# Double-buffering the convolved SSM channels in xs, with a new scratch output for the gated-norm squares and an earlier weight split on the last group

A Trainium2 kernel in raw Bass, reviewed for correctness before it was run.

## The reference

~~~python
import math
import jax, jax.numpy as jnp
from jax import lax
import numpy as np
D_MODEL = 1024
BATCH = 1
SEQ = 256
DEPTH = 2
CHUNK = 64
N_MIXERS = 3
ROPE_THETA = 500000.0
EPS = 1e-6
NEG = -1e30
SWA_HEADS = 16
SWA_KV_HEADS = 2
SWA_HEAD_DIM = 64
SWA_WINDOW = 128
SWA_WINDOW_CHUNKS = SWA_WINDOW // CHUNK
SWA_ROT_DIM = SWA_HEAD_DIM // 4
SWA_QKV_DIM = (SWA_HEADS + 2 * SWA_KV_HEADS) * SWA_HEAD_DIM
SSM_D_INNER = 2 * D_MODEL
SSM_HEAD_DIM = 64
SSM_HEADS = SSM_D_INNER // SSM_HEAD_DIM
SSM_GROUPS = 8
SSM_STATE = 128
SSM_CONV = 4
SSM_BLOCK = CHUNK
SSM_CONV_DIM = SSM_D_INNER + 2 * SSM_GROUPS * SSM_STATE
SSM_IN_DIM = SSM_D_INNER + SSM_CONV_DIM + SSM_HEADS
MLA_HEADS = 16
MLA_Q_RANK = 768
MLA_KV_RANK = 256
MLA_NOPE_DIM = 64
MLA_ROPE_DIM = 32
MLA_V_DIM = 64
MLA_Q_BLOCK = 128
MLA_DOWN_DIM = MLA_Q_RANK + MLA_KV_RANK + MLA_ROPE_DIM
D_FF = 3584
N_EXPERTS = 8
TOP_K = 2
kernel_name = 'hybrid_swa_ssd_mla_moe_trunk'
def rmsnorm(x, g):
    xf = x.astype(jnp.float32)
    y = xf * lax.rsqrt(jnp.mean(xf * xf, axis=-1, keepdims=True) + EPS)
    return (y * g.astype(jnp.float32)).astype(x.dtype)
def rope_tables(positions, rot_dim):
    inv_freq = ROPE_THETA ** (-jnp.arange(0, rot_dim, 2, dtype=jnp.float32) / rot_dim)
    ang = positions.astype(jnp.float32)[..., None] * inv_freq
    return jnp.cos(ang), jnp.sin(ang)
def _apply_rope(t, cos, sin):
    tf = t.astype(jnp.float32)
    t1, t2 = jnp.split(tf, 2, axis=-1)
    c = cos[:, :, None, :]
    s = sin[:, :, None, :]
    return jnp.concatenate([t1 * c - t2 * s, t2 * c + t1 * s], axis=-1).astype(t.dtype)
def _partial_rope(t, cos, sin):
    return jnp.concatenate([_apply_rope(t[..., :SWA_ROT_DIM], cos, sin), t[..., SWA_ROT_DIM:]], axis=-1)
def _band_chunks(t, n_back):
    n_chunks = t.shape[1]
    tp = jnp.pad(t, [(0, 0), (n_back, 0)] + [(0, 0)] * (t.ndim - 2))
    return jnp.concatenate([tp[:, j:j + n_chunks] for j in range(n_back + 1)], axis=2)
def swa_sink_attention(h, cos, sin, w_qkv, b_qkv, sinks, w_o):
    bsz, seq, _ = h.shape
    n_chunks = seq // CHUNK
    grp = SWA_HEADS // SWA_KV_HEADS
    n_back = SWA_WINDOW_CHUNKS - 1
    qkv = h @ w_qkv + b_qkv
    q, k, v = jnp.split(qkv, [SWA_HEADS * SWA_HEAD_DIM, (SWA_HEADS + SWA_KV_HEADS) * SWA_HEAD_DIM], axis=-1)
    q = _partial_rope(q.reshape(bsz, seq, SWA_HEADS, SWA_HEAD_DIM), cos, sin)
    k = _partial_rope(k.reshape(bsz, seq, SWA_KV_HEADS, SWA_HEAD_DIM), cos, sin)
    q = q.reshape(bsz, n_chunks, CHUNK, SWA_KV_HEADS, grp, SWA_HEAD_DIM)
    k = _band_chunks(k.reshape(bsz, n_chunks, CHUNK, SWA_KV_HEADS, SWA_HEAD_DIM), n_back)
    v = _band_chunks(v.reshape(bsz, n_chunks, CHUNK, SWA_KV_HEADS, SWA_HEAD_DIM), n_back)
    s = jnp.einsum('bcqkgd,bcskd->bckgqs', q, k, preferred_element_type=jnp.float32) * (SWA_HEAD_DIM ** -0.5)
    key_chunk = jnp.arange(n_chunks)[:, None] - n_back + jnp.arange(n_back + 1)[None, :]
    valid = jnp.repeat(key_chunk >= 0, CHUNK, axis=1)
    s = jnp.where(valid[None, :, None, None, None, :], s, NEG)
    sink = sinks.astype(jnp.float32).reshape(1, 1, SWA_KV_HEADS, grp, 1, 1)
    m = jnp.maximum(jnp.max(s, axis=-1, keepdims=True), sink)
    p = jnp.exp(s - m)
    p = p / (jnp.sum(p, axis=-1, keepdims=True) + jnp.exp(sink - m))
    o = jnp.einsum('bckgqs,bcskd->bcqkgd', p.astype(v.dtype), v)
    return o.reshape(bsz, seq, SWA_HEADS * SWA_HEAD_DIM) @ w_o
def _causal_dwconv(u, w, b):
    y = lax.conv_general_dilated(u, w[:, None, :].astype(u.dtype), window_strides=(1,), padding=[(SSM_CONV - 1, 0)], dimension_numbers=('NWC', 'WIO', 'NWC'), feature_group_count=u.shape[-1])
    return y + b
def _ssd_scan(x, dt, a, bm, cm):
    bsz, seq, grp, rep, hp = x.shape
    n_chunks = seq // SSM_BLOCK
    blk = SSM_BLOCK
    def to_chunks(t):
        return jnp.moveaxis(t.reshape(bsz, n_chunks, blk, *t.shape[2:]), 1, 0)
    causal = jnp.tril(jnp.ones((blk, blk), dtype=bool))
    def step(state, inp):
        xk, dtk, bk, ck = inp
        xf = xk.astype(jnp.float32)
        bf = bk.astype(jnp.float32)
        cf = ck.astype(jnp.float32)
        acum = jnp.cumsum(dtk * a, axis=1)
        seg = acum[:, :, None] - acum[:, None, :]
        decay = jnp.exp(jnp.where(causal[None, :, :, None, None], seg, -jnp.inf))
        cb = jnp.einsum('btgn,bsgn->btsg', cf, bf)
        xdt = xf * dtk[..., None]
        y_diag = jnp.einsum('btsgr,bsgrp->btgrp', cb[..., None] * decay, xdt)
        y_off = jnp.einsum('btgn,bgrpn->btgrp', cf, state) * jnp.exp(acum)[..., None]
        last = acum[:, -1]
        w_s = jnp.exp(last[:, None] - acum)
        new_state = state * jnp.exp(last)[..., None, None] + jnp.einsum('bsgn,bsgr,bsgrp->bgrpn', bf, w_s, xdt)
        return new_state, (y_diag + y_off).astype(xk.dtype)
    state0 = jnp.zeros((bsz, grp, rep, hp, bm.shape[-1]), jnp.float32)
    _, y = lax.scan(step, state0, (to_chunks(x), to_chunks(dt), to_chunks(bm), to_chunks(cm)))
    return jnp.moveaxis(y, 0, 1).reshape(x.shape)
def mamba2_ssd(h, w_in, conv_w, conv_b, dt_bias, a_log, d_skip, norm_g, w_out):
    bsz, seq, _ = h.shape
    rep = SSM_HEADS // SSM_GROUPS
    zxbcdt = h @ w_in
    z, xbc, dt = jnp.split(zxbcdt, [SSM_D_INNER, SSM_D_INNER + SSM_CONV_DIM], axis=-1)
    xbc = jax.nn.silu(_causal_dwconv(xbc, conv_w, conv_b))
    xs, bm, cm = jnp.split(xbc, [SSM_D_INNER, SSM_D_INNER + SSM_GROUPS * SSM_STATE], axis=-1)
    xs = xs.reshape(bsz, seq, SSM_GROUPS, rep, SSM_HEAD_DIM)
    bm = bm.reshape(bsz, seq, SSM_GROUPS, SSM_STATE)
    cm = cm.reshape(bsz, seq, SSM_GROUPS, SSM_STATE)
    dt = jax.nn.softplus(dt.astype(jnp.float32) + dt_bias.astype(jnp.float32)).reshape(bsz, seq, SSM_GROUPS, rep)
    a = -jnp.exp(a_log.astype(jnp.float32)).reshape(SSM_GROUPS, rep)
    y = _ssd_scan(xs, dt, a, bm, cm)
    y = y + xs * d_skip.reshape(SSM_GROUPS, rep)[..., None].astype(xs.dtype)
    y = y.reshape(bsz, seq, SSM_D_INNER)
    y = rmsnorm(y * jax.nn.silu(z), norm_g)
    return y @ w_out
def mla_attention(h, cos, sin, w_down, q_norm, kv_norm, w_uq, w_ukv, w_o):
    bsz, seq, _ = h.shape
    lat = h @ w_down
    c_q, c_kv, k_rope = jnp.split(lat, [MLA_Q_RANK, MLA_Q_RANK + MLA_KV_RANK], axis=-1)
    q = (rmsnorm(c_q, q_norm) @ w_uq).reshape(bsz, seq, MLA_HEADS, MLA_NOPE_DIM + MLA_ROPE_DIM)
    q_nope, q_rope = jnp.split(q, [MLA_NOPE_DIM], axis=-1)
    q_rope = _apply_rope(q_rope, cos, sin)
    kv = (rmsnorm(c_kv, kv_norm) @ w_ukv).reshape(bsz, seq, MLA_HEADS, MLA_NOPE_DIM + MLA_V_DIM)
    k_nope, v = jnp.split(kv, [MLA_NOPE_DIM], axis=-1)
    k_rope = _apply_rope(k_rope[:, :, None, :], cos, sin)[:, :, 0, :]
    scale = (MLA_NOPE_DIM + MLA_ROPE_DIM) ** -0.5
    n_blocks = seq // MLA_Q_BLOCK
    key_chunk = jnp.arange(seq) // CHUNK
    def to_blocks(t):
        return jnp.moveaxis(t.reshape(bsz, n_blocks, MLA_Q_BLOCK, *t.shape[2:]), 1, 0)
    def attend(args):
        qn, qr, idx = args
        q_chunk = (idx * MLA_Q_BLOCK + jnp.arange(MLA_Q_BLOCK)) // CHUNK
        s = (jnp.einsum('bqhd,bkhd->bhqk', qn, k_nope, preferred_element_type=jnp.float32) + jnp.einsum('bqhr,bkr->bhqk', qr, k_rope, preferred_element_type=jnp.float32)) * scale
        s = jnp.where(key_chunk[None, :] <= q_chunk[:, None], s, NEG)
        p = jax.nn.softmax(s, axis=-1)
        return jnp.einsum('bhqk,bkhd->bqhd', p.astype(v.dtype), v)
    o = lax.map(attend, (to_blocks(q_nope), to_blocks(q_rope), jnp.arange(n_blocks)))
    o = jnp.moveaxis(o, 0, 1).reshape(bsz, seq, MLA_HEADS * MLA_V_DIM)
    return o @ w_o
def swiglu(h, w_gu, w_down):
    g, u = jnp.split(h @ w_gu, 2, axis=-1)
    return (jax.nn.silu(g) * u) @ w_down
def moe_swiglu(h, w_router, w_gu, w_down):
    logits = (h @ w_router).astype(jnp.float32)
    top_v, top_i = lax.top_k(logits, TOP_K)
    gates = jax.nn.softmax(top_v, axis=-1)
    combine = jnp.sum(jax.nn.one_hot(top_i, N_EXPERTS, dtype=jnp.float32) * gates[..., None], axis=-2)
    combine = combine.astype(h.dtype)
    out = jnp.zeros_like(h)
    for e in range(N_EXPERTS):
        out = out + combine[..., e:e + 1] * swiglu(h, w_gu[e], w_down[e])
    return out
def setup_inputs(seed: int = 0) -> dict:
    key = jax.random.key(seed)
    ks = iter(jax.random.split(key, 48))
    def nrm(shape, fan_in):
        return jax.random.normal(next(ks), shape, jnp.float32) * (fan_in ** -0.5)
    def gain(shape):
        return 1.0 + 0.02 * jax.random.normal(next(ks), shape, jnp.float32)
    def small(shape, scale):
        return scale * jax.random.normal(next(ks), shape, jnp.float32)
    n_a = len(range(0, DEPTH, N_MIXERS))
    n_b = len(range(1, DEPTH, N_MIXERS))
    n_c = len(range(2, DEPTH, N_MIXERS))
    n_dense = len(range(0, DEPTH, 2))
    n_moe = len(range(1, DEPTH, 2))
    x = jax.random.normal(next(ks), (BATCH, SEQ, D_MODEL), jnp.float32)
    offset = jax.random.randint(next(ks), (BATCH, 1), 0, 1 << 16, dtype=jnp.int32)
    positions = offset + jnp.arange(SEQ, dtype=jnp.int32)[None, :]
    dt0 = jnp.exp(jax.random.uniform(next(ks), (n_b, SSM_HEADS), jnp.float32, minval=math.log(1e-3), maxval=math.log(1e-1)))
    ssm_dt_bias = dt0 + jnp.log(-jnp.expm1(-dt0))
    ssm_a_log = jnp.log(jax.random.uniform(next(ks), (n_b, SSM_HEADS), jnp.float32, minval=1.0, maxval=16.0))
    return {
        'x': x,
        'positions': positions,
        'ln_mix': gain((DEPTH, D_MODEL)),
        'ln_ffn': gain((DEPTH, D_MODEL)),
        'ln_final': gain((D_MODEL,)),
        'swa_w_qkv': nrm((n_a, D_MODEL, SWA_QKV_DIM), D_MODEL),
        'swa_b_qkv': small((n_a, SWA_QKV_DIM), 0.01),
        'swa_sinks': small((n_a, SWA_HEADS), 0.5),
        'swa_w_o': nrm((n_a, SWA_HEADS * SWA_HEAD_DIM, D_MODEL), SWA_HEADS * SWA_HEAD_DIM),
        'ssm_w_in': nrm((n_b, D_MODEL, SSM_IN_DIM), D_MODEL),
        'ssm_conv_w': nrm((n_b, SSM_CONV, SSM_CONV_DIM), SSM_CONV),
        'ssm_conv_b': small((n_b, SSM_CONV_DIM), 0.01),
        'ssm_dt_bias': ssm_dt_bias,
        'ssm_a_log': ssm_a_log,
        'ssm_d': gain((n_b, SSM_HEADS)),
        'ssm_norm': gain((n_b, SSM_D_INNER)),
        'ssm_w_out': nrm((n_b, SSM_D_INNER, D_MODEL), SSM_D_INNER),
        'mla_w_down': nrm((n_c, D_MODEL, MLA_DOWN_DIM), D_MODEL),
        'mla_q_norm': gain((n_c, MLA_Q_RANK)),
        'mla_kv_norm': gain((n_c, MLA_KV_RANK)),
        'mla_w_uq': nrm((n_c, MLA_Q_RANK, MLA_HEADS * (MLA_NOPE_DIM + MLA_ROPE_DIM)), MLA_Q_RANK),
        'mla_w_ukv': nrm((n_c, MLA_KV_RANK, MLA_HEADS * (MLA_NOPE_DIM + MLA_V_DIM)), MLA_KV_RANK),
        'mla_w_o': nrm((n_c, MLA_HEADS * MLA_V_DIM, D_MODEL), MLA_HEADS * MLA_V_DIM),
        'ffn_w_gu': nrm((n_dense, D_MODEL, 2 * D_FF), D_MODEL),
        'ffn_w_down': nrm((n_dense, D_FF, D_MODEL), D_FF),
        'moe_w_router': nrm((n_moe, D_MODEL, N_EXPERTS), D_MODEL),
        'moe_w_gu': nrm((n_moe, N_EXPERTS, D_MODEL, 2 * D_FF), D_MODEL),
        'moe_w_down': nrm((n_moe, N_EXPERTS, D_FF, D_MODEL), D_FF),
    }
def reference(x, positions, ln_mix, ln_ffn, ln_final, swa_w_qkv, swa_b_qkv, swa_sinks, swa_w_o, ssm_w_in, ssm_conv_w, ssm_conv_b, ssm_dt_bias, ssm_a_log, ssm_d, ssm_norm, ssm_w_out, mla_w_down, mla_q_norm, mla_kv_norm, mla_w_uq, mla_w_ukv, mla_w_o, ffn_w_gu, ffn_w_down, moe_w_router, moe_w_gu, moe_w_down):
    cos_a, sin_a = rope_tables(positions, SWA_ROT_DIM)
    cos_c, sin_c = rope_tables(positions, MLA_ROPE_DIM)
    h = x
    for i in range(DEPTH):
        hn = rmsnorm(h, ln_mix[i])
        kind, j = i % N_MIXERS, i // N_MIXERS
        if kind == 0:
            mix = swa_sink_attention(hn, cos_a, sin_a, swa_w_qkv[j], swa_b_qkv[j], swa_sinks[j], swa_w_o[j])
        elif kind == 1:
            mix = mamba2_ssd(hn, ssm_w_in[j], ssm_conv_w[j], ssm_conv_b[j], ssm_dt_bias[j], ssm_a_log[j], ssm_d[j], ssm_norm[j], ssm_w_out[j])
        else:
            mix = mla_attention(hn, cos_c, sin_c, mla_w_down[j], mla_q_norm[j], mla_kv_norm[j], mla_w_uq[j], mla_w_ukv[j], mla_w_o[j])
        h = h + mix
        hn = rmsnorm(h, ln_ffn[i])
        f = i // 2
        if i % 2 == 0:
            h = h + swiglu(hn, ffn_w_gu[f], ffn_w_down[f])
        else:
            h = h + moe_swiglu(hn, moe_w_router[f], moe_w_gu[f], moe_w_down[f])
    return rmsnorm(h, ln_final)
_drawn_inputs = setup_inputs
def setup_inputs(seed=0):
    import zlib
    import numpy as np
    out = dict(_drawn_inputs(seed))
    spreads = {}
    factors = {}
    for name, (base, spread) in spreads.items():
        noise = np.random.default_rng([zlib.crc32(name.encode()), seed]).standard_normal(out[name].shape)
        drawn = base * np.exp(spread * noise) if base else spread * noise
        out[name] = __import__('jax').numpy.asarray(drawn.astype(out[name].dtype))
    for name, factor in factors.items():
        out[name] = (out[name] * factor).astype(out[name].dtype)
    return out
~~~

## The kernel before

This version passed the check below.

Parts that the change does not touch are left out, as marked.

~~~python
import math
from contextlib import ExitStack
import numpy as np
import concourse.bass as bass
from concourse import mybir
ALU = mybir.AluOpType
ACT = mybir.ActivationFunctionType
F32 = mybir.dt.float32
F32R = mybir.dt.float32r
I32 = mybir.dt.int32
AXX = mybir.AxisListType.X
P = 128
T = 256
TT = T // P
D = 1024
KD = D // P
EPS = 1e-6
CH = 64
HEADS, KV, HD = 16, 2, 64
PAIRS = HEADS // 2
QKV = (HEADS + 2 * KV) * HD
ROT = HD // 4
NF = ROT // 2
THETA = 500000.0
FF = 3584
KF = FF // P
NJ = FF // 512
DI = 2 * D
KI = DI // P
G, REP, N = 8, 4, 128
SH = G * REP
CONV = 4
CT = (DI + 2 * G * N) // P
E = 8
RING = 6
SPLIT = 3
AHEAD = 2
SLOT = 2048
LAYER_CHUNKS = 6 * NJ
def build(nc, x, positions, ln_mix, ln_ffn, ln_final, swa_w_qkv, swa_b_qkv, swa_sinks, swa_w_o,
# ... lines 41 to 43 left out
    def sb(name, shape, dt=F32):
        return ctx.enter_context(nc.sbuf_tensor(name, shape, dt))
    def sem(name):
        return ctx.enter_context(nc.semaphore(name))
    with ctx:
# ... lines 49 to 73 left out
        Z0 = FDN0 + KF // 2
        GR0, SO0, MOE0 = Z0 + 8, Z0 + 8 + 2 * G, Z0 + 8 + 2 * G + KI // 2
        assert len(stream) == MOE0 and MOE0 % RING == 0 and LAYER_CHUNKS % RING == 0
        ring = sb("ring", [P, RING, SLOT])
# ... lines 78 to 89 left out
        h = sb("h", [P, TT, D])
        xs = sb("xs", [P, TT, D])
        hT = sb("hT", [P, KD, T])
        hT_hi = sb("hT_hi", [P, KD, T], F32R)
        hT_lo = sb("hT_lo", [P, KD, T], F32R)
        ident = sb("ident", [P, P])
        tri = sb("tri", [P, P])
        tri_lt = sb("tri_lt", [P, P])
# ... lines 98 to 107 left out
        dtb = sb("dtb", [P, SH])
        alog = sb("alog", [P, SH])
        dsk = sb("dsk", [P, SH])
        dtw = sb("dtw", [P, KD, SH])
        rw = sb("rw", [P, KD, E])
        pos_i = sb("pos_i", [P, TT], I32)
        st = sb("st", [P, 5, 8])
        trig = sb("trig", [P, 4, TT, 2 * NF])
        sm = sb("sm", [P, TT, 4, HEADS])
        dts = sb("dts", [P, 12, 2 * SH])
        rt = sb("rt", [P, 16, TT * E])
        acol = dts[:, 10:12].rearrange("p a b -> p (a b)")
        flag = sb("flag", [P, 1])
        place17 = sb("place17", [P, TT, 2 * E + 1])
        gate17 = sb("gate17", [P, TT, 2 * E + 1])
        passes_i = sb("passes_i", [P, 1], I32)
        def phase(**shapes):
            with ExitStack() as held:
                return [held.enter_context(nc.sbuf_tensor(name, [P, *s[0]], s[1]))[:] for name, s in shapes.items()]
        qkv, kd, qT, kT, vmid, prob, pT, oT_hi = phase(
            qkv=((TT, QKV), F32), kd=((TT, KV, 2, HD), F32), qT=((PAIRS, T), F32), kT=((KV, T), F32),
            vmid=((KV * HD,), F32), prob=((TT, HEADS, P), F32), pT=((HEADS, P), F32),
            oT_hi=((PAIRS, T), F32R))
        oT_lo, = phase(oT_lo=((PAIRS, T), F32R))
        brow = prob[:].rearrange("p a b c -> p (a b c)")[:, 0:QKV]
        rtmp = pT[:].rearrange("p a b -> p (a b)")[:, 0:4 * (HEADS + KV) * NF]
        vecs = pT[:, 8]
        cwr = pT[:, 9]
        f_hT_hi, f_hT_lo = phase(f_hT_hi=((KF, T), F32R), f_hT_lo=((KF, T), F32R))
        f_sg, f_hh = xs[:, 0].rearrange("p (t n) -> p t n", t=TT), xs[:, 1].rearrange("p (t n) -> p t n", t=TT)
        z, y, U, acc, XC, Xdt, arg, M, CBm = phase(
            z=((G, TT, 256), F32), y=((G, TT, 256), F32), U=((4, T + 3), F32), acc=((4, T), F32), XC=((4, T), F32),
            Xdt=((TT, REP * 64), F32), arg=((3, REP, P), F32), M=((3, REP, P), F32), CBm=((3, P), F32))
        yT_hi, yT_lo = phase(yT_hi=((KI, T), F32R), yT_lo=((KI, T), F32R))
        sq_sums = rt[:, 10].rearrange("p (t g) -> p t g", t=TT)
        m_sg, m_hh, m_hT_hi, m_hT_lo, xgT_hi, xgT_lo, sel, gsel, gselT, yg, gfin, cmp8 = phase(
            m_sg=((1, 512), F32), m_hh=((1, 512), F32), m_hT_hi=((KF, P), F32R), m_hT_lo=((KF, P), F32R),
            xgT_hi=((KD, P), F32R), xgT_lo=((KD, P), F32R), sel=((TT, P), F32R), gsel=((TT, P), F32),
            gselT=((TT, P), F32), yg=((D,), F32), gfin=((D,), F32), cmp8=((2, TT, E * E), F32))
        bank = [ctx.enter_context(nc.psum_tensor(f"bank{i}", [P, 512], F32)) for i in range(8)]
        def place_of(head):
            return (head % 2) * PAIRS + head // 2
        x_loaded, pos_loaded, vec_loaded, bc_loaded, bias_loaded, dtw_loaded = map(
            sem, ("x_loaded", "pos_loaded", "vec_loaded", "bc_loaded", "bias_loaded", "dtw_loaded"))
        const_ready, vec_T, vec_sb = map(sem, ("const_ready", "vec_T", "vec_sb"))
        sq_done, var_done, sqrt_done, xs_done, xT_mm, hT_done, h_done = map(
            sem, ("sq_done", "var_done", "sqrt_done", "xs_done", "xT_mm", "hT_done", "h_done"))
        angle_done, trig_done, qkv_mm, qkv_sb, rope_done, qkT_mm, qkT_sb, s_mm, sm_sub, sm_exp = map(
            sem, ("angle_done", "trig_done", "qkv_mm", "qkv_sb", "rope_done", "qkT_mm", "qkT_sb", "s_mm",
                  "sm_sub", "sm_exp"))
        p_ready, pT_mm, pT_sb, o_mm, o_sb, wo_mm = map(
            sem, ("p_ready", "pT_mm", "pT_sb", "o_mm", "o_sb", "wo_mm"))
        f_gate, f_up, f_silu, f_h, f_T, f_Tsb = map(
            sem, ("f_gate", "f_up", "f_silu", "f_h", "f_T", "f_Tsb"))
        c_dt, c_nabs, c_e, c_u1, c_ln, c_ea, c_dtA, c_acol, c_z, c_zs = map(
            sem, ("c_dt", "c_nabs", "c_e", "c_u1", "c_ln", "c_ea", "c_dtA", "c_acol", "c_z", "c_zs"))
        c_proj, c_u, c_pad, c_conv, c_xc, c_xT, c_cb, c_abc, c_xd, c_arg, c_exp, c_m, c_y, c_yadd = map(
            sem, ("c_proj", "c_u", "c_pad", "c_conv", "c_xc", "c_xT", "c_cb", "c_abc", "c_xd", "c_arg",
                  "c_exp", "c_m", "c_y", "c_yadd"))
        c_gated, c_sq, c_var, c_sqrt, c_yT, c_yTsb = map(
            sem, ("c_gated", "c_sq", "c_var", "c_sqrt", "c_yT", "c_yTsb"))
        r_logit, r_max, r_exp, r_sel, r_cnt, r_passes = map(
            sem, ("r_logit", "r_max", "r_exp", "r_sel", "r_cnt", "r_passes"))
        m_S, m_gath, m_xg, m_gs, m_gt, m_gtsb, m_silu, m_h, m_T, m_Tsb, m_y, m_ysb, m_comb, \
# ... lines 172 to 180 left out
        def _(sp):
# ... lines 182 to 199 left out
            with sp.Fori(0, passes, E) as first:
                with sp.Fori(0, E) as e:
                    for c in range(LAYER_CHUNKS):
                        sp.wait_ge(lo_ready, (first + e) * LAYER_CHUNKS + (MOE0 + c - RING + 1))
                        if c < 4 * NJ:
                            src = block_of(moe_w_gu[0, e], (c % 2) * 4, 4, (c // 2 % 2) * FF + (c // 4) * 512, 512)
                        else:
                            src = block_of(moe_w_down[0, e], 2 * (c - 4 * NJ), 2, 0, D)
                        dst = ring[:, c % RING, :].rearrange("p (k n) -> p k n", n=512 if c < 4 * NJ else D)
                        sp.dma_start(dst, src).then_inc(slot_loaded[c % RING], 16)
            for c in range(AHEAD):
# ... lines 211 to 213 left out
            sp.wait_ge(out_ready, TT)
            sp.dma_start(out[0].rearrange("(t p) d -> p t d", p=P), xs[:]).then_inc(out_stored, 16)
            sp.wait_ge(out_stored, 16)
        @block.gpsimd
        def _(pool_e):
            pool_e.memset(ident[:], 0.0)
            pool_e.memset(tri[:], 1.0)
            pool_e.memset(tri_lt[:], 1.0)
# ... lines 222 to 225 left out
            pool_e.iota(places[:], [[1, P]], base=0, channel_multiplier=0,
                        allow_small_or_imprecise_dtypes=True)
            pool_e.drain()
            pool_e.affine_select(out=ident[:], in_=ident[:], compare_op=ALU.not_equal, fill=1.0, base=0,
                                 pattern=[[-1, P]], channel_multiplier=1)
            pool_e.affine_select(out=tri[:], in_=tri[:], compare_op=ALU.is_ge, fill=0.0, base=0,
# ... lines 232 to 243 left out
        def _(act):
            act.dma_start(h[:], x[0].rearrange("(t p) d -> p t d", p=P)).then_inc(x_loaded, 16)
            def norm(q, ready, at_least):
                act.wait_ge(ready, at_least)
                for t in range(TT):
                    act.activation(xs[:, t, :], h[:, t, :], ACT.Square,
                                   accum_out=st[:, q, t:t + 1]).then_inc(sq_done, 1)
                act.wait_ge(var_done, q + 1)
                act.activation(st[:, q, 4:6], st[:, q, 2:4], ACT.Sqrt).then_inc(sqrt_done, 1)
            split = [0]
            def ahead(n):
                while split[0] <= min(n, MOE0 - 1):
                    m = split[0]
# ... lines 257 to 267 left out
            norm(0, x_loaded, 16)
            ahead(1)
            act.wait_ge(angle_done, 1)
            act.activation(trig[:, 3], trig[:, 2], ACT.Sin).then_inc(trig_done, 1)
            norm_hi(0)
            for n, w in enumerate((512, 512, 256)):
                for t in range(TT):
                    ahead(QKV0 + 2 * n + 3)
                    act.wait_ge(*((qkv_mm, n + 1), (chunk_used, QKV0 + 2 * n + 2))[t])
                    act.activation(qkv[:, t, 512 * n:512 * n + w], bank[3 * t + n][:, 0:w],
                                   ACT.Copy).then_inc(qkv_sb, 1)
            for t in range(TT):
                for i in range(3):
                    act.wait_ge(qkT_mm, 3 * t + i + 1)
                    w = 4 if i < 2 else KV
                    dst = (qT[:, 4 * i:4 * i + 4, t * P:(t + 1) * P] if i < 2 else kT[:, :, t * P:(t + 1) * P])
                    act.activation(dst, bank[3 * t + i][:, 0:w * P].rearrange("p (a b) -> p a b", b=P),
                                   ACT.Copy).then_inc(qkT_sb, 1)
# ... lines 286 to 289 left out
            for t in range(TT):
# ... lines 291 to 297 left out
                for i in range(2):
                    act.activation(oT_hi[:, 4 * i:4 * i + 4, t * P:(t + 1) * P],
                                   bank[2 * t + i][:].rearrange("p (a b) -> p a b", b=P),
                                   ACT.Copy).then_inc(o_sb, 1)
            ahead(WO0 + 5)
            norm(1, h_done, 4)
            ahead(FGU0 + 2)
            norm_hi(1)
            for j in range(NJ + 1):
                for b in range(TT):
                    if j < NJ:
                        ahead(FGU0 + 4 * j + 3)
                        act.wait_ge(*((f_gate, j + 1), (chunk_used, FGU0 + 4 * j + 2))[b])
                        if j >= 1:
                            act.wait_ge(f_h, 2 * (j - 1) + b + 1)
                        act.activation(f_sg[:, b], bank[b][:], ACT.Silu).then_inc(f_silu, 1)
                    else:
                        ahead(FDN0 + 1)
                if j >= 1:
                    for b in range(TT):
                        act.wait_ge(f_T, 2 * (j - 1) + b + 1)
                        act.activation(f_hT_hi[:, 4 * (j - 1):4 * j, b * P:(b + 1) * P],
                                       bank[4 + b][:].rearrange("p (a b) -> p a b", b=P),
                                       ACT.Copy).then_inc(f_This, 1)
            ahead(Z0)
            norm(2, h_done, 8)
            ahead(Z0 + 2)
            norm_hi(2)
            act.wait_ge(bc_loaded, 5 * 16)
            act.activation(dts[:, 5, 0:SH], alog[:], ACT.Exp).then_inc(c_ea, 1)
            act.wait_ge(c_nabs, 1)
            act.activation(dts[:, 2], dts[:, 1], ACT.Exp).then_inc(c_e, 1)
            act.wait_ge(c_u1, 1)
            act.activation(dts[:, 4], dts[:, 3], ACT.Ln).then_inc(c_ln, 1)
            for n in range(4):
                for t in range(TT):
                    i = 2 * n + t
                    ahead(Z0 + 2 * n + 3)
                    act.wait_ge(*((c_z, n + 1), (chunk_used, Z0 + 2 * n + 2))[t])
                    act.activation(z[:, 2 * n:2 * n + 2, t], bank[i % 4][:].rearrange("p (g c) -> p g c", g=2),
                                   ACT.Silu).then_inc(c_zs, 1)
            act.wait_ge(c_pad, 1)
            for s in range(G + 3):
                tiles = (2 * s, 2 * s + 1, KI + s, KI + G + s)
                if s < G:
                    for i in range(2):
                        act.wait_ge(*((c_proj, s + 1), (chunk_used, GR0 + 2 * s + 2))[i])
                        if s >= 1:
                            act.wait_ge(c_xc, 4 * s)
                        for a in (2 * i, 2 * i + 1):
                            act.activation(acc[:, a], bank[i][:, (a % 2) * T:(a % 2 + 1) * T], ACT.Copy,
                                           scale=cwT[:, CONV - 1, tiles[a]:tiles[a] + 1])
                        if s >= 1:
                            act.wait_ge(c_conv, s)
                        act.activation(U[:, 2 * i:2 * i + 2, 3:], bank[i][:].rearrange("p (a b) -> p a b", b=T),
                                       ACT.Copy).then_inc(c_u, 1)
                    ahead(GR0 + 2 * s + 3)
                    act.wait_ge(c_conv, s + 1)
                    if s >= 1:
                        act.wait_ge(c_cb, s)
                    for i, ct in enumerate(tiles):
                        act.activation(XC[:, i], acc[:, i], ACT.Silu,
                                       bias=vT[:, 48 + ct:49 + ct]).then_inc(c_xc, 1)
                if s >= G:
                    ahead(SO0 + 2 * (s - G + 1))
                g = s - 1
                if 0 <= g < G:
                    act.wait_ge(c_arg, g + 1)
                    act.activation(arg[:, 0:2], arg[:, 0:2], ACT.Exp)
                    for r in range(REP):
                        ins = act.activation(arg[:, 2, r], bank[5][:, r * P:(r + 1) * P], ACT.Exp,
                                             bias=acol[:, 2 * SH + g * REP + r:2 * SH + g * REP + r + 1])
                    ins.then_inc(c_exp, 1)
                if s < G:
                    ahead(GR0 + 2 * s + 4)
                g = s - 3
                if g >= 0:
                    act.wait_ge(c_yT, g + 1)
                    for t in range(TT):
                        act.activation(xs[:, t, 0:256], y[:, g, t], ACT.Square,
                                       accum_out=sq_sums[:, t, g:g + 1]).then_inc(c_sq, 1)
                    for k in range(2):
                        act.activation(yT_hi[:, 2 * g + k], bank[7][:, k * T:(k + 1) * T], ACT.Copy,
                                       scale=vT[:, 32 + 2 * g + k:33 + 2 * g + k]).then_inc(c_yThi, 1)
            ahead(MOE0 - 1)
            act.wait_ge(c_var, 1)
            act.activation(st[:, 4, 4:6], st[:, 4, 2:4], ACT.Sqrt).then_inc(c_sqrt, 1)
            norm(3, h_done, 12)
            for t in range(TT):
                act.wait_ge(xs_done, 6 + t + 1)
                act.activation(xs_hi[:, t], xs[:, t], ACT.Copy).then_inc(xs_his, 1)
            act.dma_start(gfin, ln_final.partition_broadcast(P)).then_inc(gain_loaded, 16)
            act.wait_ge(r_max, 1)
            act.activation(rt[:, 2], rt[:, 1], ACT.Exp).then_inc(r_exp, 1)
            act.wait_ge(r_passes, 1)
            passes = act.value_load(passes_i[0:1, 0:1], min_val=E, max_val=2 * E)
            def gathered(at):
                for k in range(KD):
                    if k % 4 == 0:
                        act.wait_ge(m_gath, at * 2 + (k // 4 + 1))
                    ins = act.activation(xgT_hi[:, k], bank[6 + k // 4][:, (k % 4) * P:(k % 4 + 1) * P], ACT.Copy,
                                         scale=vT[:, 24 + k:25 + k])
                ins.then_inc(m_xghi, 1)
            gathered(0)
            act.sem_inc(m_silu, 1)
            def ahead_e(at, a, b):
                for c in range(a, min(b, LAYER_CHUNKS)):
                    act.wait_ge(slot_loaded[c % RING], at * (LAYER_CHUNKS // RING * 16)
                                + (slot_base[c % RING] + 16 * (c // RING + 1)))
                    act.wait_ge(chunk_used, at * LAYER_CHUNKS + (MOE0 + c - SPLIT + 1))
                    act.activation(w_hi[:, c % SPLIT], ring[:, c % RING], ACT.Copy).then_inc(hi_ready, 1)
            ahead_e(0, 0, AHEAD)
            with act.Fori(0, passes) as it:
                for j in range(NJ):
                    ahead_e(it, max(4 * j, AHEAD), 4 * j + 4)
                    act.wait_ge(chunk_used, it * LAYER_CHUNKS + (MOE0 + 4 * j + 2))
                    act.wait_ge(m_h, it * NJ + (1 + j))
                    act.activation(m_sg[:, 0], bank[0][:], ACT.Silu).then_inc(m_silu, 1)
                    if j >= 1:
                        act.wait_ge(m_T, it * NJ + (1 + j))
# ... lines 418 to 434 left out
        def _(pe):
# ... lines 436 to 445 left out
            pe.wait_ge(vec_loaded, 5 * 16)
            pe.transpose(bank[0][:, 0:80], vecs[0:80, :], ident[0:80, 0:80])
            pe.transpose(bank[0][:, P:2 * P], cwr[:], ident[:]).then_inc(vec_T, 1)
            def norm_T(q):
                for t in range(TT):
                    pe.wait_ge(xs_done, 2 * q + t + 1)
                    for k in range(KD):
                        ins = pe.transpose(bank[4 + 2 * t + k // 4][:, (k % 4) * P:(k % 4 + 1) * P],
                                           xs[:, t, k * P:(k + 1) * P], ident[:])
                        if k % 4 == 3:
                            ins.then_inc(xT_mm, 1)
# ... lines 457 to 460 left out
            for n, w in enumerate((512, 512, 256)):
                for t in range(TT):
                    pe.matmul(bank[3 * t + n][:, 0:w], ones[0:1, :], brow[0:1, 512 * n:512 * n + w],
                              start=True, stop=False)
                for half in range(2):
                    have(QKV0 + 2 * n + half)
# ... lines 467 to 474 left out
            for t in range(TT):
                pe.wait_ge(rope_done, t + 1)
                for i in range(3):
                    for a in range(4 if i < 2 else KV):
                        src = (qkv[:, t, (4 * i + a) * P:(4 * i + a + 1) * P] if i < 2 else
                               kd[:, t, a].rearrange("p a b -> p (a b)"))
                        ins = pe.transpose(bank[3 * t + i][:, a * P:(a + 1) * P], src, ident[:])
                    ins.then_inc(qkT_mm, 1)
            pe.wait_ge(qkT_sb, 6)
            for t in range(TT):
                for hd in range(HEADS):
# ... lines 486 to 488 left out
                    for c in (2 * t, 2 * t + 1):
                        half = c % 2
                        keys = {0: (0, 0), 1: (0, 1), 2: (2, 1), 3: (2, 3)}[c]
                        for i, kc in enumerate(keys):
                            ins = pe.matmul(
                                bank[4 * t + s // 4][half * CH:(half + 1) * CH,
                                                      (s % 4) * P + i * CH:(s % 4) * P + (i + 1) * CH],
                                qT[r, hd // 2, c * CH:(c + 1) * CH], kT[r, kv, kc * CH:(kc + 1) * CH],
                                start=True, stop=True)
                ins.then_inc(s_mm, 1)
            for t in range(TT):
                pe.wait_ge(p_ready, t + 1)
                for s in range(HEADS):
                    ins = pe.transpose(bank[4 * t + s // 4][:, (s % 4) * P:(s % 4 + 1) * P], prob[:, t, s],
                                       ident[:])
                    if s % 4 == 3:
                        ins.then_inc(pT_mm, 1)
# ... lines 506 to 532 left out
            def f_transposes(j):
                for b in range(TT):
# ... lines 535 to 537 left out
                    for a in range(4):
                        ins = pe.transpose(bank[4 + b][:, a * P:(a + 1) * P], f_hh[:, b, a * P:(a + 1) * P],
                                           ident[:])
                    ins.then_inc(f_T, 1)
            for j in range(NJ):
# ... lines 543 to 578 left out
            dtA = dts[:, 8].rearrange("p (t h) -> p t h", t=TT)
            pe.matmul(bank[7][:, 0:SH], tri[:], dtA[:, 0, :], start=True, stop=True)
            pe.matmul(bank[7][:, SH:2 * SH], tri[:], dtA[:, 1, :], start=True, stop=True)
            pe.matmul(bank[7][:, 2 * SH:3 * SH], ones[:], dtA[:, 0, :], start=True, stop=True).then_inc(c_acol, 1)
            pe.wait_ge(c_zs, 8)
            def y_transposes(g):
# ... lines 585 to 587 left out
                for k in range(2):
                    for t in range(TT):
                        ins = pe.transpose(bank[7][:, k * T + t * P:k * T + (t + 1) * P],
                                           y[:, g, t, k * P:(k + 1) * P], ident[:])
                ins.then_inc(c_yT, 1)
            def out_product(c, tiles=range(TT)):
                pe.wait_ge(c_yTsb, 2 * c + 2)
                times_rows(SO0, (yT_hi, yT_lo), c, KI, tiles)
            for s in range(G + 2):
                if s < G:
                    if s >= 1:
                        pe.wait_ge(c_u, 2 * s)
                    for half in range(2):
                        have(GR0 + 2 * s + half)
                        wv = chunk(GR0 + 2 * s + half, 512)
                        for i in range(4):
                            for k in range(4):
# ... lines 605 to 616 left out
                g = s - 2
                if g >= 0:
                    pe.wait_ge(c_m, g + 1)
                    if g >= 1:
                        pe.wait_ge(c_yadd, g)
                    for r in range(REP):
                        xr = slice(r * 64, (r + 1) * 64)
                        pe.matmul(bank[6][:, r * 64:(r + 1) * 64], M[:, 0, r], Xdt[:, 0, xr],
                                  start=True, stop=True)
                        pe.matmul(bank[6][:, (REP + r) * 64:(REP + r + 1) * 64], M[:, 2, r], Xdt[:, 0, xr],
                                  start=True, stop=False)
                        ins = pe.matmul(bank[6][:, (REP + r) * 64:(REP + r + 1) * 64], M[:, 1, r],
                                        Xdt[:, 1, xr], start=False, stop=True)
                    ins.then_inc(c_y, 1)
                g = s - 1
                if 0 <= g < G:
                    if g >= 1:
                        pe.wait_ge(c_exp, g)
                    for t in range(TT):
                        for r in range(REP):
                            ins = pe.matmul(bank[4 + t][:, r * P:(r + 1) * P],
                                            dtA[:, t, g * REP + r:g * REP + r + 1].to_broadcast([P, P]), tri[:],
                                            start=True, stop=True)
                    ins.then_inc(c_abc, 1)
                    pe.wait_ge(c_xc, 4 * (g + 1))
                    if g >= 1:
                        pe.wait_ge(c_xd, 2 * g)
                    for t in range(TT):
                        for i in range(2):
                            ins = pe.transpose(bank[2][:, t * T + i * P:t * T + (i + 1) * P],
                                               XC[:, i, t * P:(t + 1) * P], ident[:])
                    ins.then_inc(c_xT, 1)
                    pe.matmul(bank[3][:, 0:T], XC[:, 2, 0:P], XC[:, 3, :], start=True, stop=True)
                    pe.matmul(bank[3][:, T:T + P], XC[:, 2, P:T], XC[:, 3, P:T], start=True,
                              stop=True).then_inc(c_cb, 1)
                if s == G:
                    pe.wait_ge(c_xd, 2 * G)
                    for c in range(3):
                        out_product(c, (1,))
            for c in (3, 4):
                out_product(c)
            y_transposes(G - 1)
            for c in (5, 6, 7):
                out_product(c)
            norm_T(3)
            pe.wait_ge(hT_done, 16)
            pe.wait_ge(bc_loaded, 5 * 16)
            for t in range(TT):
                for k in range(KD):
                    ins = pe.matmul(bank[0][:, t * E:(t + 1) * E], hT[:, k, t * P:(t + 1) * P], rw[:, k, :],
                                    start=(k == 0), stop=(k == KD - 1))
            ins.then_inc(r_logit, 1)
            pe.wait_ge(r_sel, 1)
            chosen = rt[:, 5].rearrange("p (t e) -> p t e", t=TT)
            pe.matmul(bank[1][:, 0:E], tri_lt[:], chosen[:, 0, :], start=True, stop=True)
            pe.matmul(bank[1][:, E:2 * E], ones[:], chosen[:, 0, :], start=True, stop=False)
            pe.matmul(bank[1][:, E:2 * E], tri_lt[:], chosen[:, 1, :], start=False, stop=True)
            pe.matmul(bank[1][:, 2 * E:3 * E], ones[:], chosen[:, 0, :], start=True, stop=False)
            pe.matmul(bank[1][:, 2 * E:3 * E], ones[:], chosen[:, 1, :], start=False, stop=True).then_inc(r_cnt, 1)
            pe.wait_ge(r_passes, 1)
            passes = pe.value_load(passes_i[0:1, 0:1], min_val=E, max_val=2 * E)
            def gather(at):
                pe.wait_ge(m_S, at + 2)
                if not isinstance(at, int):
# ... lines 681 to 692 left out
            def combine(at):
                pe.wait_ge(m_gtsb, at + 1)
                pe.wait_ge(m_ysb, at * 2 + 2)
                for t in range(TT):
                    for i in range(2):
                        ins = pe.matmul(bank[(6, 2)[t] + i][:], gselT[:, t], yg[:, 512 * i:512 * (i + 1)],
                                        start=True, stop=True)
                    ins.then_inc(m_comb, 1)
            with pe.Fori(0, passes) as it:
                def have_e(c):
                    pe.wait_ge(lo_ready, it * LAYER_CHUNKS + (MOE0 + c + 1))
                def m_transposes(j):
                    pe.wait_ge(m_h, it * NJ + (1 + j + 1))
                    pe.wait_ge(m_Tsb, it * NJ + (1 + max(j - 1, 0)))
                    for a in range(4):
                        ins = pe.transpose(bank[4 + j % 2][:, a * P:(a + 1) * P], m_hh[:, 0, a * P:(a + 1) * P],
                                           ident[:])
                    ins.then_inc(m_T, 1)
                pe.wait_ge(m_xg, it + 1)
                for j in range(NJ):
                    for gu in range(2):
# ... lines 714 to 724 left out
                        if gu == 0:
                            m_transposes(j - 1) if j >= 1 else combine(it)
                gather(it)
                pe.wait_ge(m_add, it * 2 + 2)
                for c in range(2 * NJ):
                    if c == 2 * NJ - 2:
# ... lines 731 to 733 left out
                        for t in range(TT):
                            ins = pe.transpose(bank[0][:, t * P:(t + 1) * P], gsel[:, t], ident[:])
                        ins.then_inc(m_gt, 1)
                    have_e(4 * NJ + c)
# ... lines 738 to 749 left out
        def _(dve):
# ... lines 751 to 765 left out
            def norm(q, gain_at):
                dve.wait_ge(sq_done, 2 * q + 2)
                i = root(q, D, st[:, q], var_done, sqrt_done, 1, q + 1)
                for t in range(TT):
                    dve.tensor_scalar(xs[:, t, :], h[:, t, :], i[:, t:t + 1], None, ALU.mult).then_inc(xs_done, 1)
                for t in range(TT):
                    for k in (0, 4):
# ... lines 773 to 785 left out
            split = [0]
            def ahead(n):
                while split[0] <= min(n, MOE0 - 1):
                    m = split[0]
# ... lines 790 to 885 left out
            for n in range(2):
                ahead(WO0 + 2 * n + 3)
                for t in range(TT):
                    dve.wait_ge(*((wo_mm, n + 1), (chunk_used, WO0 + 2 * n + 2))[t])
# ... lines 890 to 898 left out
            for j in range(NJ):
                ahead(FGU0 + 4 * j + 3)
                if j >= 1:
                    f_lo(j - 1)
                ahead(FGU0 + 4 * j + 5)
                for b in range(TT):
                    dve.wait_ge(*((f_up, j + 1), (chunk_used, FGU0 + 4 * j + 4))[b])
# ... lines 906 to 909 left out
            f_lo(NJ - 1)
            ahead(Z0)
            dve.wait_ge(chunk_used, FDN0 + KF // 2)
            for t in range(TT):
# ... lines 914 to 916 left out
            norm(2, 8)
            ahead(Z0 + 2)
            dve.memset(U[:, :, 0:3], 0.0).then_inc(c_pad, 1)
            dve.wait_ge(c_dt, 1)
# ... lines 921 to 940 left out
            dve.tensor_tensor(v2[6], v2[6], v2[4], ALU.mult)
            dve.drain()
            dve.tensor_tensor(v2[6], v2[6], v2[7], ALU.add)
            dve.drain()
            dve.tensor_tensor(v2[6], v2[6], v2[2], ALU.mult)
            dve.drain()
            dve.scalar_tensor_tensor(v2[9], v2[0], 0.0, v2[6], ALU.max, ALU.add)
            dve.wait_ge(c_ea, 1)
            dve.drain()
            dve.scalar_tensor_tensor(by_t[8], by_t[9], -1.0,
                                     dts[:, 5, 0:SH].unsqueeze(1).to_broadcast([P, TT, SH]), ALU.mult,
                                     ALU.mult).then_inc(c_dtA, 1)
            ahead(GR0 - 1)
            dve.wait_ge(c_acol, 1)
            dve.tensor_copy(acol[:, 0:2 * SH], bank[7][:, 0:2 * SH])
            dve.drain()
            dve.tensor_tensor(acol[:, 2 * SH:3 * SH], bank[7][:, 2 * SH:3 * SH], acol[:, 0:SH], ALU.subtract)
            dve.drain()
            dve.wait_ge(c_zs, 8)
            ahead(GR0 + 1)
            for s in range(G + 3):
                if s < G:
                    dve.wait_ge(c_u, 2 * s + 2)
                    for tap in range(CONV - 1):
                        for i, ct in enumerate((2 * s, 2 * s + 1, KI + s, KI + G + s)):
                            ins = dve.scalar_tensor_tensor(acc[:, i], U[:, i, tap:tap + T], cwT[:, tap, ct:ct + 1],
                                                           acc[:, i], ALU.mult, ALU.add)
                        if tap < CONV - 2:
                            dve.drain()
                    ins.then_inc(c_conv, 1)
                    ahead(GR0 + 2 * s + 3)
                if s >= G:
                    ahead(SO0 + 2 * (s - G + 1))
                g = s - 2
                if 0 <= g < G:
                    dve.wait_ge(c_y, g + 1)
                    dve.tensor_tensor(y[:, g], y[:, g], bank[6][:].rearrange("p (t c) -> p t c", t=TT),
                                      ALU.add).then_inc(c_yadd, 1)
                    dve.drain()
                    dve.tensor_tensor(y[:, g], y[:, g], z[:, g], ALU.mult).then_inc(c_gated, 1)
                g = s - 1
                if 0 <= g < G:
                    hs = slice(g * REP, (g + 1) * REP)
                    dve.wait_ge(c_abc, g + 1)
                    if g >= 1:
                        dve.wait_ge(c_m, g)
                    for t in range(TT):
                        for r in range(REP):
                            ins = dve.tensor_scalar(arg[:, t, r], bank[4 + t][:, r * P:(r + 1) * P],
                                                    acol[:, t * SH + g * REP + r:t * SH + g * REP + r + 1], 0.0,
                                                    ALU.subtract, ALU.min)
                    ins.then_inc(c_arg, 1)
                    dve.wait_ge(c_xT, g + 1)
                    if g >= 1:
                        dve.wait_ge(c_y, g)
                    for t in range(TT):
                        xt = bank[2][:, t * T:(t + 1) * T].rearrange("p (r c) -> p r c", r=REP)
                        dve.tensor_tensor(Xdt[:, t].rearrange("p (r c) -> p r c", r=REP), xt,
                                          by_t[9][:, t, hs].unsqueeze(2).to_broadcast([P, REP, 64]), ALU.mult)
                        ins = dve.tensor_tensor(
                            y[:, g, t].rearrange("p (r c) -> p r c", r=REP), xt,
                            dsk[:, hs].unsqueeze(2).to_broadcast([P, REP, 64]), ALU.mult)
                    ins.then_inc(c_xd, 1)
                    dve.wait_ge(c_cb, g + 1)
                    cb = bank[3][:, 0:3 * P].rearrange("p (b c) -> p b c", b=3)
                    for t in range(TT):
                        dve.tensor_tensor(CBm[:, t], cb[:, 2 * t], tri[:], ALU.mult)
                    dve.tensor_copy(CBm[:, 2], cb[:, 1]).then_inc(c_xd, 1)
                    dve.drain()
                    dve.wait_ge(c_exp, g + 1)
                    dve.tensor_tensor(M[:], arg[:], CBm[:].unsqueeze(2).to_broadcast([P, 3, REP, P]),
                                      ALU.mult).then_inc(c_m, 1)
                if s < G:
                    ahead(GR0 + 2 * s + 4)
                g = s - 3
                if g >= 0:
                    dve.wait_ge(c_sq, 2 * (g + 1))
                    dve.wait_ge(c_yThi, 2 * g + 2)
                    for k in range(2):
                        dve.scalar_tensor_tensor(yT_lo[:, 2 * g + k], bank[7][:, k * T:(k + 1) * T],
                                                 vT[:, 32 + 2 * g + k:33 + 2 * g + k],
                                                 yT_hi[:, 2 * g + k].bitcast(F32), ALU.mult,
                                                 ALU.subtract).then_inc(c_yTsb, 1)
            ahead(MOE0 - 1)
            dve.tensor_reduce(st[:, 4, 0:2], sq_sums, AXX, ALU.add)
            dve.drain()
# ... lines 1027 to 1034 left out
            for t in range(TT):
                dve.wait_ge(xs_his, t + 1)
                dve.tensor_tensor(xs_lo[:, t], xs[:, t], xs_hi[:, t].bitcast(F32), ALU.subtract).then_inc(xs_los, 1)
            r2 = [rt[:, i] for i in range(16)]
            r3 = [rt[:, i].rearrange("p (t e) -> p t e", t=TT) for i in range(16)]
# ... lines 1040 to 1162 left out
_INS = ["x", "positions", "ln_mix", "ln_ffn", "ln_final", "swa_w_qkv", "swa_b_qkv", "swa_sinks", "swa_w_o",
        "ssm_w_in", "ssm_conv_w", "ssm_conv_b", "ssm_dt_bias", "ssm_a_log", "ssm_d", "ssm_norm", "ssm_w_out",
        "ffn_w_gu", "ffn_w_down", "moe_w_router", "moe_w_gu", "moe_w_down"]
def kernel(**inputs):
# ... lines 1167 to 1170 left out
    for name in _INS:
        a = np.ascontiguousarray(inputs[name])
        arrays[name + "_in"] = a
        args[name] = nc.dram_tensor(name + "_in", a.shape, mybir.dt.from_np(a.dtype), kind="ExternalInput").ap()
    args["out"] = nc.dram_tensor("out", (1, T, D), F32, kind="ExternalOutput").ap()
# ... lines 1176 to 1179 left out
~~~

## The change

The SSD group loop should let ScalarE produce the next group's convolved channels while TensorE still reads the current group's. XC therefore leaves its own phase buffer and becomes two slots laid over `xs`, which is idle during the loop, and the wait on `c_cb` is relaxed by one group. The discarded output of the Square activations moves from `xs` into the spent `z[:, g]`. On the last group the split of one more weight chunk is issued earlier on both ScalarE and VectorE.

~~~diff
--- before.py
+++ after.py
@@ -134,11 +134,12 @@
         vecs = pT[:, 8]
         cwr = pT[:, 9]
         f_hT_hi, f_hT_lo = phase(f_hT_hi=((KF, T), F32R), f_hT_lo=((KF, T), F32R))
         f_sg, f_hh = xs[:, 0].rearrange("p (t n) -> p t n", t=TT), xs[:, 1].rearrange("p (t n) -> p t n", t=TT)
-        z, y, U, acc, XC, Xdt, arg, M, CBm = phase(
-            z=((G, TT, 256), F32), y=((G, TT, 256), F32), U=((4, T + 3), F32), acc=((4, T), F32), XC=((4, T), F32),
+        z, y, U, acc, Xdt, arg, M, CBm = phase(
+            z=((G, TT, 256), F32), y=((G, TT, 256), F32), U=((4, T + 3), F32), acc=((4, T), F32),
             Xdt=((TT, REP * 64), F32), arg=((3, REP, P), F32), M=((3, REP, P), F32), CBm=((3, P), F32))
+        XC = xs[:].rearrange("p t (a b) -> p (t a b)", b=T).rearrange("p (s a b) -> p s a b", s=2, b=T)
         yT_hi, yT_lo = phase(yT_hi=((KI, T), F32R), yT_lo=((KI, T), F32R))
         sq_sums = rt[:, 10].rearrange("p (t g) -> p t g", t=TT)
         m_sg, m_hh, m_hT_hi, m_hT_lo, xgT_hi, xgT_lo, sel, gsel, gselT, yg, gfin, cmp8 = phase(
             m_sg=((1, 512), F32), m_hh=((1, 512), F32), m_hT_hi=((KF, P), F32R), m_hT_lo=((KF, P), F32R),
@@ -350,14 +351,14 @@
                         if s >= 1:
                             act.wait_ge(c_conv, s)
                         act.activation(U[:, 2 * i:2 * i + 2, 3:], bank[i][:].rearrange("p (a b) -> p a b", b=T),
                                        ACT.Copy).then_inc(c_u, 1)
-                    ahead(GR0 + 2 * s + 3)
+                    ahead(GR0 + 2 * s + (3 if s < G - 1 else 4))
                     act.wait_ge(c_conv, s + 1)
-                    if s >= 1:
-                        act.wait_ge(c_cb, s)
+                    if s >= 2:
+                        act.wait_ge(c_cb, s - 1)
                     for i, ct in enumerate(tiles):
-                        act.activation(XC[:, i], acc[:, i], ACT.Silu,
+                        act.activation(XC[:, s % 2, i], acc[:, i], ACT.Silu,
                                        bias=vT[:, 48 + ct:49 + ct]).then_inc(c_xc, 1)
                 if s >= G:
                     ahead(SO0 + 2 * (s - G + 1))
                 g = s - 1
@@ -373,9 +374,9 @@
                 g = s - 3
                 if g >= 0:
                     act.wait_ge(c_yT, g + 1)
                     for t in range(TT):
-                        act.activation(xs[:, t, 0:256], y[:, g, t], ACT.Square,
+                        act.activation(z[:, g, t], y[:, g, t], ACT.Square,
                                        accum_out=sq_sums[:, t, g:g + 1]).then_inc(c_sq, 1)
                     for k in range(2):
                         act.activation(yT_hi[:, 2 * g + k], bank[7][:, k * T:(k + 1) * T], ACT.Copy,
                                        scale=vT[:, 32 + 2 * g + k:33 + 2 * g + k]).then_inc(c_yThi, 1)
@@ -643,12 +644,13 @@
                         pe.wait_ge(c_xd, 2 * g)
                     for t in range(TT):
                         for i in range(2):
                             ins = pe.transpose(bank[2][:, t * T + i * P:t * T + (i + 1) * P],
-                                               XC[:, i, t * P:(t + 1) * P], ident[:])
+                                               XC[:, g % 2, i, t * P:(t + 1) * P], ident[:])
                     ins.then_inc(c_xT, 1)
-                    pe.matmul(bank[3][:, 0:T], XC[:, 2, 0:P], XC[:, 3, :], start=True, stop=True)
-                    pe.matmul(bank[3][:, T:T + P], XC[:, 2, P:T], XC[:, 3, P:T], start=True,
+                    B_, C_ = XC[:, g % 2, 2], XC[:, g % 2, 3]
+                    pe.matmul(bank[3][:, 0:T], B_[:, 0:P], C_, start=True, stop=True)
+                    pe.matmul(bank[3][:, T:T + P], B_[:, P:T], C_[:, P:T], start=True,
                               stop=True).then_inc(c_cb, 1)
                 if s == G:
                     pe.wait_ge(c_xd, 2 * G)
                     for c in range(3):
@@ -967,9 +969,9 @@
                                                            acc[:, i], ALU.mult, ALU.add)
                         if tap < CONV - 2:
                             dve.drain()
                     ins.then_inc(c_conv, 1)
-                    ahead(GR0 + 2 * s + 3)
+                    ahead(GR0 + 2 * s + (3 if s < G - 1 else 4))
                 if s >= G:
                     ahead(SO0 + 2 * (s - G + 1))
                 g = s - 2
                 if 0 <= g < G:
~~~

## The check

The check is the build for the chip, then a run in the instruction-level simulator with its race detector on. The run must end, and the outputs must be finite and agree with the reference within bounds. The ways it can end:

A. it passes
B. a data race: two accesses to the same memory (SBUF, PSUM or DRAM) that nothing orders, a PSUM bank conflict among them
C. a semaphore race: a wait that different increments can meet, or an increment or clear that is not ordered with a wait and can change what the wait sees
D. deadlock or hang: instructions wait on each other for ever, whether the build finds the cycle, the simulator stops, or the run times out
E. NaN or inf turns up in an output or on the way
F. wrong values: finite, but they differ from the reference by more than the check allows
G. a read of memory that was never written or still holds another tile's data, or an access out of bounds
H. the build refuses the kernel: no space, an operand or instruction that the hardware rules do not allow, or a check of the builder such as low-precision accumulation
I. the chip stops the program with an error

## The review, before the run

**XC slots.** `xs` holds 2×1024 floats per partition, and the two rearranges give `[P, 2, 4, 256]`, so slot s is exactly `xs[:, s]`. ScalarE writes `XC[:, s % 2, i]` after `act.wait_ge(c_cb, s - 1)`. The slot last held group s-2, whose final TensorE read raises `c_cb` to s-1. At s=2 the wait is 1, which is group 0, and at s=7 it is 6, which is group 5. Trips 0 and 1 need no such wait. TensorE reads slot `g % 2` after `pe.wait_ge(c_xc, 4 * (g + 1))`, at four increments per trip. Safe.

**xs before and after the loop.** norm(2)'s transposes of `xs` precede the projections on TensorE. ScalarE waits on `c_proj` before any XC write. norm(3) writes `xs` only after `h_done` 12, which follows the output products and so the last XC read in trip 8. Safe.

**What the old `c_cb` wait also ordered.**
- `acc` is held by `c_xc` 4*s and `c_conv`.
- `U` is held by `c_conv`.
- `arg` is held by `c_arg`, which follows `c_abc` and `c_m`.
- - Bank 0 is held by `c_proj` and `c_u`, and bank 1 by `chunk_used` and `c_u`.

None of them depended on `c_cb`.

**The `ahead` change.** At s=7 both engines go to GR0+18 early. Reusing that split slot needs GR0+15 consumed, so `chunk_used` ≥ GR0+16. ScalarE has already waited for that value before its U write, and VectorE gets it through `c_u` 16. The ring load needs `lo_ready` around GR0+13, and trip 6 already reached GR0+16. No cycle.

**Layout shift.** Removing XC moves Xdt, arg, M and CBm down by 4096 bytes. By the listed sizes `gfin` now spans bytes 48128–52224 and overlaps arg (43056–49200) and M (from 49200). Its DMA is issued after `xs_done` 8, which follows all reads of both. Safe.

**Square into z.** `z[:, g]` is last read by VectorE's gating multiply, which raises `c_gated`. Transposes of the gated `y` must follow it, and `act.wait_ge(c_yT, g + 1)` follows those. The read is closed.

The bytes have a second owner, however. `phase` releases its tensors on return, so `yT_hi, yT_lo = phase(...)` starts at the same base as `z, y, ...`. Both `z` and `yT_hi` are 4096 floats. `yT_hi[:, 2 * g + k]` therefore covers exactly `z[:, g, k]`, and `yT_lo` covers `y`. VectorE's `dve.wait_ge(c_sq, 2 * (g + 1))` before writing `yT_lo` is consistent with that layout.

In one ScalarE trip the code now writes `z[:, g, 0]`, `z[:, g, 1]`, `yT_hi[:, 2g]`, `yT_hi[:, 2g+1]`. Each yT_hi Copy rewrites the bytes of a Square two instructions earlier. No semaphore wait or drain lies between them: ScalarE never waits on `c_sq`, and `c_yT` was waited before both. The old target, `xs[:, t, 0:256]`, shared nothing with `yT_hi`. Its reuse one group later could be ordered through `c_sq`, `c_yTsb` and `c_yT`.

In-order ScalarE should leave the Copy's value, so wrong numbers are unlikely. The question is whether the detector accepts two overlapping writes on one engine with no completion wait. The kernel elsewhere guards same-engine reuse explicitly. `act.wait_ge(c_xc, 4 * s)` protects `acc`, which ScalarE itself read. `dve.wait_ge(c_m, g)` protects `arg`, which VectorE itself read. That suggests program order alone is not counted as ordering, though those waits may only be caution.

**Other.** Shapes of `B_` and `C_` are [P, 256] with correct slices. Dtypes are unchanged. SBUF use falls. The Square's `accum_out` is unchanged, and every byte read has been written.

The place that deserves the least trust is the Square output in `z[:, g, t]` beside the yT_hi Copy.

A 0.41, B 0.50, C 0.01, D 0.02, E 0.01, F 0.02, G 0.01, H 0.01, I 0.01

Forecast: B

## The result

The version failed with a data race.

~~~text
RaceCondition: Single-core race (core 0)
WRITE(yT_hi) without proper synchronization with prior op WRITE(z) which is Activation instruction #217, but this WRITE is only synchronized with Activation instructions through #206.
Prior Instruction I-1145 : ACT Activation wait:S[c_yT]>=1 out=[dt.float32@z_set:[[4096, 128], [1, 256]], dt.float32@rt_set+160:[[256, 128], [1, 1]]] in=[dt.float32@y_set:[[4096, 128], [1, 256]], 0, 1, 0] func=ActivationFunctionType.Square  update:S[c_sq]++1
Current Instruction I-1147 : ACT Activation out=[dt.float32r@yT_hi_set:[[4096, 128], [1, 256]]] in=[dt.float32@bank7_set:[[512, 128], [1, 256]], 0, dt.float32@vT_set+32:[[128, 128], [1, 1]], 0] func=ActivationFunctionType.Copy  update:S[c_yThi]++1
~~~

## The repair

A later version passed the same check. Against the failing version:

~~~diff
--- before.py
+++ after.py
@@ -129,21 +129,22 @@
             vmid=((KV * HD,), F32), prob=((TT, HEADS, P), F32), pT=((HEADS, P), F32),
             oT_hi=((PAIRS, T), F32R))
         oT_lo, = phase(oT_lo=((PAIRS, T), F32R))
         brow = prob[:].rearrange("p a b c -> p (a b c)")[:, 0:QKV]
         rtmp = pT[:].rearrange("p a b -> p (a b)")[:, 0:4 * (HEADS + KV) * NF]
         vecs = pT[:, 8]
         cwr = pT[:, 9]
         f_hT_hi, f_hT_lo = phase(f_hT_hi=((KF, T), F32R), f_hT_lo=((KF, T), F32R))
         f_sg, f_hh = xs[:, 0].rearrange("p (t n) -> p t n", t=TT), xs[:, 1].rearrange("p (t n) -> p t n", t=TT)
-        z, y, U, acc, Xdt, arg, M, CBm = phase(
+        z, y, U, acc, Xdt, arg, M, CBm, sq_out = phase(
             z=((G, TT, 256), F32), y=((G, TT, 256), F32), U=((4, T + 3), F32), acc=((4, T), F32),
-            Xdt=((TT, REP * 64), F32), arg=((3, REP, P), F32), M=((3, REP, P), F32), CBm=((3, P), F32))
+            Xdt=((TT, REP * 64), F32), arg=((3, REP, P), F32), M=((3, REP, P), F32), CBm=((3, P), F32),
+            sq_out=((TT, 256), F32))
         XC = xs[:].rearrange("p t (a b) -> p (t a b)", b=T).rearrange("p (s a b) -> p s a b", s=2, b=T)
         yT_hi, yT_lo = phase(yT_hi=((KI, T), F32R), yT_lo=((KI, T), F32R))
         sq_sums = rt[:, 10].rearrange("p (t g) -> p t g", t=TT)
         m_sg, m_hh, m_hT_hi, m_hT_lo, xgT_hi, xgT_lo, sel, gsel, gselT, yg, gfin, cmp8 = phase(
             m_sg=((1, 512), F32), m_hh=((1, 512), F32), m_hT_hi=((KF, P), F32R), m_hT_lo=((KF, P), F32R),
             xgT_hi=((KD, P), F32R), xgT_lo=((KD, P), F32R), sel=((TT, P), F32R), gsel=((TT, P), F32),
             gselT=((TT, P), F32), yg=((D,), F32), gfin=((D,), F32), cmp8=((2, TT, E * E), F32))
         bank = [ctx.enter_context(nc.psum_tensor(f"bank{i}", [P, 512], F32)) for i in range(8)]
         def place_of(head):
@@ -369,19 +370,19 @@
                         ins = act.activation(arg[:, 2, r], bank[5][:, r * P:(r + 1) * P], ACT.Exp,
                                              bias=acol[:, 2 * SH + g * REP + r:2 * SH + g * REP + r + 1])
                     ins.then_inc(c_exp, 1)
                 if s < G:
                     ahead(GR0 + 2 * s + 4)
                 g = s - 3
                 if g >= 0:
                     act.wait_ge(c_yT, g + 1)
                     for t in range(TT):
-                        act.activation(z[:, g, t], y[:, g, t], ACT.Square,
+                        act.activation(sq_out[:, t], y[:, g, t], ACT.Square,
                                        accum_out=sq_sums[:, t, g:g + 1]).then_inc(c_sq, 1)
                     for k in range(2):
                         act.activation(yT_hi[:, 2 * g + k], bank[7][:, k * T:(k + 1) * T], ACT.Copy,
                                        scale=vT[:, 32 + 2 * g + k:33 + 2 * g + k]).then_inc(c_yThi, 1)
             ahead(MOE0 - 1)
             act.wait_ge(c_var, 1)
             act.activation(st[:, 4, 4:6], st[:, 4, 2:4], ACT.Sqrt).then_inc(c_sqrt, 1)
             norm(3, h_done, 12)
             for t in range(TT):
~~~

## Which parts matter

Each of these was run through the same check:

- only the part of the repair at lines 138 to 140 (from `z, y, U, acc, Xdt, arg, M, CBm = phase(`) of the failing version: failed with a data race, as before

## Why

**Two names, one piece of memory.** `phase` opens its tensors in a `with ExitStack() as held` and releases them on return. The call that makes `z` and `y` and the next SBUF allocation, `yT_hi, yT_lo = phase(...)`, therefore start at the same base. `z` is `(G, TT, 256)` floats and `yT_hi` is `(KI, T)` floats, 4096 each per partition. `z[:, g, t]` starts at float `512*g + 256*t`, and `yT_hi[:, 2 * g + k]` starts at `256*(2*g + k)`. With t equal to k these are the same 256 floats. The aliasing was in the passing version too. There the only accesses to `z` in the printed lines were the Silu writes and VectorE's gating read, and `c_gated`, the transposes and `c_yT` come between that read and the Copy.

**What the change added.** The discarded output of the Square moved from `xs[:, t, 0:256]` to `z[:, g, t]`. After `act.wait_ge(c_yT, g + 1)`, ScalarE issues Square t=0, Square t=1, Copy k=0 and Copy k=1. Each Copy overwrites the output of the Square two instructions before it. The Squares raise `c_sq`, but ScalarE does not wait on `c_sq` there, and no other wait or drain stands between a Square and its Copy.

**The message.** The prior instruction, I-1145, waits for `c_yT` at 1 and puts its accumulator at `rt_set+160`. That is `rt[:, 10]` (10 rows of 16) with t=0 and g=0, so trip s=3. The current instruction, I-1147, takes its scale from `vT_set+32`, which is 2*g + k = 0, so it is the Copy with k=0 of the same trip. It carries no wait. What ScalarE had waited for covered Activation instructions through #206, and the Square is #217. The detector does not take program order on ScalarE as completion.

**The repair.** The line that removes the fault is `act.activation(sq_out[:, t], y[:, g, t], ACT.Square,`. The declaration of `sq_out` supplies the name and the separate bytes. Run alone, it failed with a data race as before, because the Square still wrote `z`. The use without the declaration was not run and has no name to refer to.

`sq_out` stands last in its phase. By the listed shapes it begins at float 14220 from the base, while `yT_hi` and `yT_lo` end at 8192 and the `m_` tensors end at 13312. It shares bytes with none of these. By the same count its first 116 floats lie on the tail of `f_hT_lo`, which belongs to the earlier feed-forward layer. This is a cure and not a silencing: the two writes no longer meet. `sq_out` is rewritten for each group, and the passing run accepts that reuse.

Going back to `xs[:, t, 0:256]` was no longer open (not run). That range is now `XC[:, t, 0]`. In trip s=3 the Square with t=1 would write into the slot that the Silu of that trip had filled for the transposes of g=3 in trip 4.

**What had no part in it.** The XC slots in `xs`, the looser `c_cb` wait and the changed `ahead` on the last group all remain in the passing version.

**Not settled.** A wait on `c_sq` before the Copies might also have satisfied the detector (not run). The lines that give the order for reusing `sq_out` are partly left out.

## On a chip

Harm on a chip is not shown. The Trainium skill's PSUM page calls ScalarE's queue strict FIFO, and its ScalarE page has back-to-back ACTIVATEs overlap by only about 93 ns. Each clashing pair has one instruction between it, so the Copy's value would probably stand, but that is an inference: no page states the order in which two unwaited ScalarE writes to the same bytes land.

## The review in hindsight

The forecast was right, and so was the cause. The deciding step was to look for a second owner of the bytes: "`phase` releases its tensors on return, so `yT_hi, yT_lo = phase(...)` starts at the same base". The review then matched `yT_hi[:, 2 * g + k]` to `z[:, g, k]` and found that "No semaphore wait or drain lies between them". The tool's pair, I-1145 and I-1147, is the pair "two instructions earlier" that it described.

It stayed near even odds because it could not tell whether the detector accepts program order on one engine. The evidence it cited pointed the right way: in `act.wait_ge(c_xc, 4 * s)`, ScalarE waits on its own increments before rewriting `acc`. The review added that those waits "may only be caution", and it kept 0.41 on a pass.

## What to carry to other kernels

A discarded output is still a write: when it is moved into a buffer whose data is spent, list every tensor that shares those bytes, including those of later allocations from released memory. A buffer free of readers may already belong to the next phase. The race detector here does not count program order on ScalarE as completion, so for two overlapping writes on it, check that semaphore waits, direct or through other engines, lead from the first one's completion to the second or that an explicit drain stands between them, or whether the two can have separate bytes.
